# A change to a kernel

A Trainium2 kernel in Tile for eight cores. Each change is traced through the code before it is run; then its result is given, and at the end why.

## The reference

~~~python
import jax, jax.numpy as jnp
from jax import lax
import numpy as np
D_MODEL = 1024
BATCH = 1
SEQ = 1024
DEPTH = 1
GRID_W = 64
D_MIX = D_MODEL
D_CONV = D_MIX // 2
D_ATTN = D_MIX - D_CONV
HEAD_DIM = 64
N_HEADS = D_ATTN // HEAD_DIM
CONV_WIDTH = 31
NA_ROWS = 8
NA_COLS = 16
D_FF = -(-8 * D_MODEL // (3 * 256)) * 256
D_IN = 2 * D_CONV + 3 * D_ATTN
EPS = 1e-6
kernel_name = "hybrid_conformer_conv_neighbourhood_attn_block"
def rms_norm(x, g):
    xf = x.astype(jnp.float32)
    y = xf * lax.rsqrt(jnp.mean(xf * xf, axis=-1, keepdims=True) + EPS)
    return (y * g.astype(jnp.float32)).astype(x.dtype)
def layer_norm(x, g, b):
    xf = x.astype(jnp.float32)
    mu = jnp.mean(xf, axis=-1, keepdims=True)
    xc = xf - mu
    y = xc * lax.rsqrt(jnp.mean(xc * xc, axis=-1, keepdims=True) + EPS)
    return (y * g.astype(jnp.float32) + b.astype(jnp.float32)).astype(x.dtype)
def conformer_conv(a, gate, dw_kernel, dw_bias, ln_g, ln_b):
    u = a * jax.nn.sigmoid(gate)
    pad = CONV_WIDTH // 2
    y = lax.conv_general_dilated(
        u, dw_kernel[:, None, :], window_strides=(1,), padding=[(pad, pad)],
        dimension_numbers=("NWC", "WIO", "NWC"), feature_group_count=u.shape[-1])
    y = y + dw_bias
    y = layer_norm(y, ln_g, ln_b)
    return jax.nn.silu(y)
def neighbourhood_attention(q, k, v, rpb):
    B, S, H, Dh = q.shape
    rows = S // GRID_W
    kh = min(NA_ROWS, rows)
    kw = NA_COLS
    qg = q.reshape(B, rows, GRID_W, H, Dh)
    kg = k.reshape(B, rows, GRID_W, H, Dh)
    vg = v.reshape(B, rows, GRID_W, H, Dh)
    cols = jnp.arange(GRID_W)
    col_start = jnp.clip(cols - kw // 2, 0, GRID_W - kw)
    col_idx = col_start[:, None] + jnp.arange(kw)[None, :]
    col_bias_idx = col_idx - cols[:, None] + (NA_COLS - 1)
    scale = Dh ** -0.5
    def row_block(r):
        row_start = jnp.clip(r - kh // 2, 0, rows - kh)
        q_r = lax.dynamic_index_in_dim(qg, r, axis=1, keepdims=False)
        k_rows = lax.dynamic_slice_in_dim(kg, row_start, kh, axis=1)
        v_rows = lax.dynamic_slice_in_dim(vg, row_start, kh, axis=1)
        k_win = k_rows[:, :, col_idx]
        v_win = v_rows[:, :, col_idx]
        s = jnp.einsum("bqhd,brqchd->bhqrc", q_r, k_win,
                       preferred_element_type=jnp.float32) * scale
        row_bias_idx = row_start + jnp.arange(kh) - r + (NA_ROWS - 1)
        bias = rpb[:, row_bias_idx][:, :, col_bias_idx]
        s = s + jnp.transpose(bias, (0, 2, 1, 3))[None].astype(jnp.float32)
        p = jax.nn.softmax(s, axis=(-2, -1))
        return jnp.einsum("bhqrc,brqchd->bqhd", p.astype(v_win.dtype), v_win)
    out = lax.map(row_block, jnp.arange(rows))
    return jnp.moveaxis(out, 0, 1).reshape(B, S, H * Dh)
def setup_float32(seed: int = 0) -> dict:
    key = jax.random.key(0)
    ks = jax.random.split(key, 16)
    f32 = jnp.float32
    n = lambda k, shape, s: (jax.random.normal(k, shape, f32) * s).astype(f32)
    return {
        "x": n(ks[0], (BATCH, SEQ, D_MODEL), 1.0),
        "norm1_g": 1.0 + n(ks[1], (DEPTH, D_MODEL), 0.02),
        "w_in": n(ks[2], (DEPTH, D_MODEL, D_IN), D_MODEL ** -0.5),
        "q_norm_g": 1.0 + n(ks[3], (DEPTH, HEAD_DIM), 0.02),
        "k_norm_g": 1.0 + n(ks[4], (DEPTH, HEAD_DIM), 0.02),
        "rpb": n(ks[5], (DEPTH, N_HEADS, 2 * NA_ROWS - 1, 2 * NA_COLS - 1), 0.1),
        "dw_kernel": n(ks[6], (DEPTH, CONV_WIDTH, D_CONV), CONV_WIDTH ** -0.5),
        "dw_bias": n(ks[7], (DEPTH, D_CONV), 0.02),
        "conv_ln_g": 1.0 + n(ks[8], (DEPTH, D_CONV), 0.02),
        "conv_ln_b": n(ks[9], (DEPTH, D_CONV), 0.02),
        "w_out": n(ks[10], (DEPTH, D_MIX, D_MODEL), D_MIX ** -0.5),
        "norm2_g": 1.0 + n(ks[11], (DEPTH, D_MODEL), 0.02),
        "w_gate": n(ks[12], (DEPTH, D_MODEL, D_FF), D_MODEL ** -0.5),
        "w_up": n(ks[13], (DEPTH, D_MODEL, D_FF), D_MODEL ** -0.5),
        "w_down": n(ks[14], (DEPTH, D_FF, D_MODEL), D_FF ** -0.5),
    }
def reference_float32(x, norm1_g, w_in, q_norm_g, k_norm_g, rpb, dw_kernel, dw_bias,
              conv_ln_g, conv_ln_b, w_out, norm2_g, w_gate, w_up, w_down):
    B, S, _ = x.shape
    splits = [D_CONV, 2 * D_CONV, 2 * D_CONV + D_ATTN, 2 * D_CONV + 2 * D_ATTN]
    for l in range(DEPTH):
        h = rms_norm(x, norm1_g[l])
        z = h @ w_in[l]
        a, gate, q, k, v = jnp.split(z, splits, axis=-1)
        conv_out = conformer_conv(a, gate, dw_kernel[l], dw_bias[l],
                                  conv_ln_g[l], conv_ln_b[l])
        q = rms_norm(q.reshape(B, S, N_HEADS, HEAD_DIM), q_norm_g[l])
        k = rms_norm(k.reshape(B, S, N_HEADS, HEAD_DIM), k_norm_g[l])
        v = v.reshape(B, S, N_HEADS, HEAD_DIM)
        attn_out = neighbourhood_attention(q, k, v, rpb[l])
        mix = jnp.concatenate([conv_out, attn_out], axis=-1)
        x = x + mix @ w_out[l]
        h = rms_norm(x, norm2_g[l])
        x = x + (jax.nn.silu(h @ w_gate[l]) * (h @ w_up[l])) @ w_down[l]
    return x
_drawn_inputs = setup_float32
def setup_float32(seed=0):
    import zlib
    import numpy as np
    out = dict(_drawn_inputs(seed))
    spreads = {}
    factors = {'norm1_g': 5.151,
     'q_norm_g': 8.0,
     'k_norm_g': 8.0,
     'rpb': 5.783,
     'dw_bias': 11.391,
     'conv_ln_g': 19.796,
     'conv_ln_b': 19.197,
     'norm2_g': 4.093}
    for name, (base, spread) in spreads.items():
        noise = np.random.default_rng([zlib.crc32(name.encode()), seed]).standard_normal(out[name].shape)
        drawn = base * np.exp(spread * noise) if base else spread * noise
        out[name] = __import__('jax').numpy.asarray(drawn.astype(out[name].dtype))
    for name, factor in factors.items():
        out[name] = (out[name] * factor).astype(out[name].dtype)
    return out
def setup_inputs():
    return {k: jnp.asarray(v).astype(jnp.bfloat16) for k, v in setup_float32(0).items()}
def reference(**inputs):
    out = reference_float32(**{k: v.astype(jnp.float32) for k, v in inputs.items()})
    return jax.tree.map(lambda v: v.astype(jnp.bfloat16), out)
~~~

## The kernel

This version passes the check below.

~~~python
import numpy as np
import ml_dtypes
import concourse.bass as bass
from concourse import mybir
from concourse.libnrt import (
    PhysicalAddress,
    get_dma_mask_from_physical,
    logical_to_physical_core_id,
)
G = [list(range(8))]
BF = mybir.dt.bfloat16
F32 = mybir.dt.float32
ACT = mybir.ActivationFunctionType
ALU = mybir.AluOpType
AX = mybir.AxisListType
POOL = mybir.EngineType.Pool
SP = mybir.EngineType.SP
AE = mybir.EngineType.Activation
EPS = 1e-6
NEG = -1e30
def input_shard_spec():
    every = ("core_a", "core_b", "hbm")
    return {
        "rpb": (None, every, None, None),
        "dw_kernel": (None, None, every),
        "dw_bias": (None, every),
        "w_gate": (None, None, "hbm"),
        "w_up": (None, None, "hbm"),
        "w_down": (None, None, "hbm"),
    }
def phys(arm, r):
    lg = arm.logical
    return logical_to_physical_core_id(lg - lg % 8 + r, arm.node_id_4 & 1, trn_type="TRN2")
def route(arm, r):
    dst = phys(arm, r)
    pa = PhysicalAddress.from_phys(dst, node_id=arm.node_id_4)
    return dict(
        pid=pa.pnc,
        routing_id=arm.pa.rid,
        dma_engine_mask=get_dma_mask_from_physical(arm.pa.phys, dst),
    )
def n_inc(arm, src, dst):
    return bin(get_dma_mask_from_physical(phys(arm, src), phys(arm, dst))).count("1")
def bc(ap, dims):
    return bass.AP(tensor=ap.tensor, offset=ap.offset, ap=[list(ap.ap[0])] + [list(d) for d in dims])
def constants():
    ident = np.eye(128, dtype=np.float32)
    p = np.arange(128)
    jbig = (p[:, None] + np.arange(248)[None, :] == 183).astype(np.float32)
    blk = (p[:, None] // 64 == p[None, :] // 64).astype(np.float32)
    i2 = (p[:, None] % 64 == np.arange(64)[None, :]).astype(np.float32)
    qr, qc = p // 8, p % 8
    st = np.clip(qr - 4, 0, 8)
    kr = np.arange(16)
    row = np.where((kr[None] >= st[:, None]) & (kr[None] < st[:, None] + 8), 0.0, NEG)
    u = np.arange(24)
    col = np.where((u[None] >= qc[:, None]) & (u[None] <= qc[:, None] + 15), 0.0, NEG)
    rest = np.concatenate([jbig, blk, i2, row, col], axis=1).astype(np.float32)
    return ident.astype(ml_dtypes.bfloat16), rest.astype(ml_dtypes.bfloat16)
def kernel(tc, ins, outs):
    nc = tc.nc
    x, w_in, out = ins["x"][0], ins["w_in"][0], outs[0][0]
    c_ident, c_rest = constants()
    d_ident = nc.inline_tensor(c_ident, name="c_ident")
    d_rest = nc.inline_tensor(c_rest, name="c_rest")
    with tc.sbuf_pool(name="sb", bufs=1) as sb, tc.psum_pool(name="ps", bufs=4) as psA, \
            tc.psum_pool(name="pt", bufs=2) as psB, tc.psum_pool(name="pa", bufs=2) as psC, \
            tc.sbuf_pool(name="wk", bufs=2) as wk:
        early_cm = tc.sbuf_pool(name="early", bufs=1)
        early = early_cm.__enter__()
        def E(shape, dt, name):
            return early.tile(shape, dt, name=name)
        def T(shape, dt, name):
            return sb.tile(shape, dt, name=name)
        def PA(shape, dt, name):
            return psA.tile(shape, dt, name=name, tag="a")
        def PB(shape, dt, name):
            return psB.tile(shape, dt, name=name, tag="b")
        def PC(shape, dt, name):
            return psC.tile(shape, dt, name=name, tag="c")
        ident = T([128, 128], BF, "ident")
        rest = T([128, 248 + 128 + 64 + 16 + 24], BF, "rest")
        jbig, blk1 = rest[:, 0:248], rest[:, 248:376]
        i2, rowm, colm = rest[:, 376:440], rest[:, 440:456], rest[:, 456:480]
        xt = [E([128, 1024], BF, f"xt{j}") for j in range(8)]
        win = E([128, 8, 5, 64], BF, "win")
        prg = T([8, 128], BF, "prg")
        prm = T([53, 128], BF, "prm")
        f2 = T([128, 24], BF, "f2")
        wo = T([128, 8, 1024], BF, "wo")
        xown = T([128, 1024], BF, "xown")
        wg = T([128, 8, 1408], BF, "wg")
        wu = T([128, 8, 1408], BF, "wu")
        hT = E([128, 8, 1024], BF, "hT")
        mixc = T([128, 4, 128], BF, "mixc")
        mixa = T([128, 4, 128], BF, "mixa")
        x2res = T([128, 2, 512], BF, "x2res")
        h2o = T([128, 8, 128], BF, "h2o")
        h2p = T([128, 8, 128], BF, "h2p")
        rp2 = T([128, 128], F32, "rp2")
        act = T([128, 11, 256], BF, "act")
        actp = T([128, 11, 256], BF, "actp")
        fin = T([128, 8, 1024], BF, "fin")
        ACTP = [(0, 4), (4, 8), (8, 11)]
        with tc.collective(
            replica_groups=G,
            shared_outs=[mixc[:], mixa[:], x2res[:], h2p[:], rp2[:], actp[:], fin[:]],
            sems=11,
        ) as cc:
            s_c, s_a, s_h, s_x, s_r = cc.sems[0:5]
            s_act = cc.sems[5:8]
            s_f = cc.sems[8:11]
            xv = x.rearrange("(r cb c) d -> cb r c d", r=16, cb=8)
            wiv = w_in.rearrange("(k p) (g n) -> p k g n", p=128, g=5)
            def ld(o, i):
                return nc.sync.dma_start(out=o, in_=i)
            def ldw(g):
                ld(win[:, :, g, :], wiv[:, :, g, bass.ds(pid * 64, 64)])
            ld(xt[0][:], xv[0])
            nc.scalar.dma_start(out=ident[:], in_=d_ident[:, :])
            nc.scalar.dma_start(out=prg[:], in_=ins["norm1_g"][0].rearrange("(k p) -> k p", p=128))
            nc.scalar.preload_act_table_set("natural_log_exp_and_others")
            ld(xt[1][:], xv[1])
            pid = nc.sync.partition_id()
            ldw(0)
            ldw(1)
            ld(xt[2][:], xv[2])
            ld(xt[3][:], xv[3])
            ldw(2)
            ldw(3)
            ld(xt[4][:], xv[4])
            ld(xt[5][:], xv[5])
            ld(xt[6][:], xv[6])
            ld(xt[7][:], xv[7])
            ldw(4)
            par = nc.sync.snap(pid % 2)
            opar = nc.sync.snap(1 - par)
            nc.vector.memset(prm[:], 0.0)
            nc.vector.memset(f2[:], 0.0)
            def ldq(o, i):
                return nc.gpsimd.dma_start(out=o, in_=i)
            ldq(rest[:], d_rest[:, :])
            rp = ins["rpb"][0, 0]
            ldq(f2[0:120, :], bass.AP(tensor=rp.tensor, offset=rp.offset, ap=[[31, 15], [1, 8], [1, 24]]))
            for h in range(2):
                ldq(prm[0:1, 64 * h:64 * h + 64], ins["q_norm_g" if h == 0 else "k_norm_g"][:, :])
                ldq(prm[1:2, 64 * h:64 * h + 64], ins["dw_bias"][:, :])
            ldq(prm[2 + 2:2 + 33, 0:64], ins["dw_kernel"][0])
            ldq(prm[2 + 1:2 + 32, 64:128], ins["dw_kernel"][0])
            ldq(prm[36:44, :], ins["norm2_g"][0].rearrange("(k p) -> k p", p=128))
            for i, nm in enumerate(("conv_ln_g", "conv_ln_b")):
                ldq(prm[44 + 4 * i:48 + 4 * i, :], ins[nm][0].rearrange("(r a p) -> a r p", r=8, a=4))
            wov = ins["w_out"][0].rearrange("(h r a p) n -> h a r p n", h=2, r=8, a=4)
            for h in range(2):
                for a in range(4):
                    ld(wo[:, 4 * h + a, :], wov[h, a])
            ld(xown[:], x.rearrange("(p c) d -> c p d", c=8)[bass.ds(pid, 1)].squeeze(0))
            gv = ins["w_gate"][0].rearrange("(k p) n -> p k n", p=128)
            uv = ins["w_up"][0].rearrange("(k p) n -> p k n", p=128)
            FFC = [(0, 256), (256, 640), (640, 1024), (1024, 1408)]
            def ld_ff(c):
                lo, hi = FFC[c]
                ld(wg[:, :, lo:hi], gv[:, :, lo:hi])
                ld(wu[:, :, lo:hi], uv[:, :, lo:hi])
            def ld_ff_after(c):
                lo = FFC[c][0]
                nc.gpsimd.memset(wg[0:1, 0, lo:lo + 2], 0.0)
                nc.gpsimd.memset(wu[0:1, 0, lo:lo + 2], 0.0)
                ld_ff(c)
            ld_ff(0)
            epsb = T([128, 1], F32, "epsb")
            nc.vector.memset(epsb[:], EPS)
            avg = T([128, 128], BF, "avg")
            nc.vector.memset(avg[:], 1.0 / 512)
            ones_v = T([128, 8, 128], BF, "ones_v")
            nc.vector.memset(ones_v[:, :, 64:128], 1.0)
            qT = T([128, 1024], BF, "qT")
            kT = T([128, 1024], BF, "kT")
            nc.vector.memset(qT[64:128, :], 0.0)
            nc.vector.memset(kT[64:128, :], 0.0)
            U = T([128, 528], BF, "U")
            nc.vector.memset(U[:, 0:8], 0.0)
            nc.vector.memset(U[:, 520:528], 0.0)
            gcol = T([128, 8], F32, "gcol")
            pcol = T([128, 53], F32, "pcol")
            ssq = T([128, 8], F32, "ssq")
            lnx = T([128, 8], F32, "lnx")
            rx = T([128, 8], F32, "rx")
            rxb = T([128, 8], BF, "rxb")
            ecol = T([128, 8], BF, "ecol")
            gq = T([128, 1], F32, "gq")
            gk = T([128, 1], F32, "gk")
            M = T([128, 17, 2, 64], BF, "M")
            kp = T([128, 34], BF, "kp")
            bedge = T([128, 3, 128], BF, "bedge")
            bint = T([128, 3, 128], BF, "bint")
            def xtile(j):
                pt = PB([128, 8, 128], BF, f"xT{j}")
                for k in range(8):
                    nc.tensor.transpose(pt[:, k, :], xt[j][:, 128 * k:128 * k + 128], ident[:])
                nc.vector.tensor_copy(out=hT[:, :, 128 * j:128 * j + 128], in_=pt[:])
            def xsq(j):
                sq = wk.tile([128, 1024], BF, name=f"sq{j}", tag="sq", bufs=1)
                nc.scalar.activation(sq[:], xt[j][:], ACT.Square, accum_out=ssq[:, j:j + 1])
            def xgram(j, pg):
                for k in range(8):
                    hs = hT[:, k, 128 * j:128 * j + 128]
                    nc.tensor.matmul(pg[:], lhsT=hs, rhs=hs, start=(k == 0), stop=(k == 7))
            def xdiag(j, pg):
                dg = wk.tile([128, 128], BF, name=f"dg{j}", tag="dg", bufs=1)
                nc.vector.scalar_tensor_tensor(dg[:], pg[:], 1.0, ident[:], ALU.mult, ALU.mult,
                                               accum_out=ssq[:, j:j + 1])
            def stats(h):
                c = slice(4 * h, 4 * h + 4)
                nc.scalar.activation(lnx[:, c], ssq[:, c], ACT.Ln, bias=epsb[:], scale=1.0 / 1024)
                nc.scalar.activation(rx[:, c], lnx[:, c], ACT.Exp, scale=-0.5)
                nc.vector.tensor_scalar(ecol[:, c], ssq[:, c], 64 * EPS / 1024, 64 * EPS * EPS, ALU.mult, ALU.add)
                nc.vector.tensor_copy(out=rxb[:, c], in_=rx[:, c])
            def z_mm(pz, g, h, c0=0, c1=512):
                for k in range(8):
                    nc.tensor.matmul(
                        pz[:, c0:c1], lhsT=win[:, k, g:g + 2, :].rearrange("p a b -> p (a b)"),
                        rhs=hT[:, k, 512 * h + c0:512 * h + c1], start=(k == 0), stop=(k == 7))
            def qk_sq(h, pz):
                sq = wk.tile([128, 512], BF, name=f"qsq{h}", tag="qsq")
                nc.scalar.activation(sq[:], pz[:], ACT.Square)
                return sq
            def qk_ss(h, sq):
                pss = (PA if h == 0 else PB)([128, 512], F32, f"qss{h}")
                nc.tensor.matmul(pss[:], lhsT=blk1, rhs=sq[:], start=True, stop=False)
                for j in range(4):
                    nc.tensor.matmul(pss[:, 128 * j:128 * j + 128], lhsT=bc(ecol[:, 4 * h + j:4 * h + j + 1], [(0, 128)]),
                                     rhs=ident[:], start=False, stop=(j == 3))
                return pss
            def qk_rs(h, pss):
                R = wk.tile([128, 512], F32, name=f"qR{h}", tag="f512", bufs=4)
                nc.scalar.activation(R[:], pss[:], ACT.Ln, scale=1.0 / 64)
                nc.scalar.activation(R[:], R[:], ACT.Exp, scale=-0.5)
                return R
            def qk_ap(h, pz, R):
                sl = slice(512 * h, 512 * h + 512)
                nc.vector.scalar_tensor_tensor(qT[0:64, sl], pz[0:64, :], gq[0:64, :], R[0:64, :], ALU.mult, ALU.mult)
                nc.vector.scalar_tensor_tensor(kT[0:64, sl], pz[64:128, :], gk[64:128, :], R[64:128, :], ALU.mult, ALU.mult)
            def r_bcast(h, defer=False, eng="act"):
                pR = PC([128, 4, 128], F32, f"pR{h}")
                for j in range(4):
                    nc.tensor.matmul(pR[:, j, :], lhsT=bc(rxb[:, 4 * h + j:4 * h + j + 1], [(0, 128)]),
                                     rhs=ident[:], start=True, stop=True)
                def copy():
                    Rs = wk.tile([128, 512], F32, name=f"Rs{h}", tag="f512", bufs=4)
                    if eng == "act":
                        nc.scalar.activation(Rs[:], pR[:].rearrange("p a b -> p (a b)"), ACT.Copy)
                    else:
                        nc.vector.tensor_copy(out=Rs[:], in_=pR[:].rearrange("p a b -> p (a b)"))
                    return Rs
                return copy if defer else copy()
            def ag_pre(h, pz, Rs, defer=False):
                zn = wk.tile([128, 512], F32, name=f"zn{h}", tag="f512", bufs=4)
                nc.vector.tensor_tensor(zn[:], pz[:], Rs[:], ALU.mult)
                e = wk.tile([64, 512], F32, name=f"sg{h}", tag="sg")
                nc.vector.tensor_scalar(e[:], zn[64:128, :], -43.0, None, ALU.max)
                def sig():
                    nc.scalar.activation(e[:], e[:], ACT.Exp, scale=-1.0)
                    nc.scalar.activation(e[:], e[:], ACT.Ln, bias=1.0)
                    nc.scalar.activation(e[:], e[:], ACT.Exp, scale=-1.0)
                if defer:
                    sig.tile = e
                    return zn, sig
                sig()
                return zn, e
            def ag_post(h, zn, e):
                av = zn[0:64, :].rearrange("p (cb r c t) -> p t cb r c", cb=4, r=16, t=2)
                rv = e[:].rearrange("p (cb r c t) -> p t cb r c", cb=4, r=16, t=2)
                for t in range(2):
                    uv_ = U[64 * t:64 * t + 64, 8:520].rearrange("p (r cb c) -> p cb r c", r=16, cb=8)
                    nc.vector.tensor_tensor(uv_[:, 4 * h:4 * h + 4], av[:, t], rv[:, t], ALU.mult)
            def z_v(h):
                pv = PB([128, 4, 64], F32, f"zv{h}")
                for j in range(4):
                    for k in range(8):
                        nc.tensor.matmul(
                            pv[:, j, :], lhsT=hT[:, k, 512 * h + 128 * j:512 * h + 128 * j + 128],
                            rhs=win[:, k, 4, :], start=(k == 0), stop=(k == 7))
                nc.vector.tensor_tensor(ones_v[:, 4 * h:4 * h + 4, 0:64], pv[:],
                                        bc(rx[:, 4 * h:4 * h + 4], [(1, 4), (0, 64)]), ALU.mult)
            srca = T([64, 8, 128], BF, "srca")
            po = [None, None]
            live = {}
            def attn_s(j):
                lo, hi = max(j - 1, 0), min(j + 2, 8)
                n = hi - lo
                s = PA([128, 384], F32, f"s{j}")
                nc.tensor.matmul(s[:, 0:128 * n], lhsT=qT[:, 128 * j:128 * j + 128],
                                 rhs=kT[:, 128 * lo:128 * hi], start=True, stop=True)
                bt = bint[:] if 0 < j < 7 else (bedge[:, 1:3] if j == 0 else bedge[:, 0:2])
                nm = wk.tile([128, 1], F32, name=f"nm{j}", tag="nm", bufs=3)
                sb_ = wk.tile([128, 384], F32, name=f"sb{j}", tag="sbias", bufs=3)
                nc.vector.tensor_tensor_reduce(sb_[:, 0:128 * n], s[:, 0:128 * n], bt.rearrange("p a b -> p (a b)"),
                                               scale=-1.0, scalar=3e38, op0=ALU.add, op1=ALU.min, accum_out=nm[:])
                p = wk.tile([128, 384], BF, name=f"p{j}", tag="p", bufs=3)
                nc.scalar.activation(p[:, 0:128 * n], sb_[:, 0:128 * n], ACT.Exp, bias=nm[:], scale=-1.0)
                live[j] = (p, lo, n)
            def attn_t(j):
                p, lo, n = live[j]
                pt = PB([128, 3, 128], BF, f"pT{j}")
                for b in range(n):
                    nc.tensor.transpose(pt[:, b, :], p[:, 128 * b:128 * b + 128], ident[:])
                ptb = wk.tile([128, 3, 128], BF, name=f"ptb{j}", tag="ptb")
                nc.vector.tensor_copy(out=ptb[:, 0:n], in_=pt[:, 0:n])
                live[j] = (ptb, lo, n)
            def attn_v(j):
                ptb, lo, n = live[j]
                h, i = j // 4, j % 4
                if i == 0:
                    po[h] = PC([128, 4, 128], F32, f"po{h}")
                for b in range(n):
                    nc.tensor.matmul(po[h][:, i, :], lhsT=ones_v[:, lo + b, :], rhs=ptb[:, b, :],
                                     start=(b == 0), stop=(b == n - 1))
            def attn_r(h):
                rc = wk.tile([64, 512], F32, name=f"orc{h}", tag="sg")
                nc.scalar.activation(rc[:], po[h][64:128].rearrange("p a b -> p (a b)"), ACT.Ln)
                nc.scalar.activation(rc[:], rc[:], ACT.Exp, scale=-1.0)
                return rc
            def attn_w(h, rc):
                nc.vector.tensor_tensor(
                    srca[:].rearrange("p c (r b) -> p b r c", b=8)[:, 4 * h:4 * h + 4],
                    po[h][0:64].rearrange("p b (r c) -> p b r c", c=8),
                    rc[:].rearrange("p (b r c) -> p b r c", b=4, c=8), ALU.mult)
            def win_scale(eng, g0, g1):
                for k in range(8):
                    eng.tensor_scalar(win[:, k, g0:g1], win[:, k, g0:g1], gcol[:, k:k + 1], 1.0, ALU.mult, ALU.mult)
            ENG = mybir.EngineType
            with tc.manual_schedule(engines={ENG.PE, ENG.Activation, ENG.DVE, ENG.Pool, ENG.SP}):
                pw = PC([128, 128], F32, "pw")
                def warm(n):
                    for _ in range(n):
                        nc.tensor.matmul(pw[:], lhsT=avg[:], rhs=avg[:], start=True, stop=True)
                warm(22)
                pp = PC([128, 64], BF, "pp")
                xtile(0)
                xsq(0)
                nc.tensor.transpose(pp[:, 56:64], prg[:, :], ident[0:8, 0:8])
                nc.vector.tensor_copy(out=gcol[:], in_=pp[:, 56:64])
                xtile(1)
                xsq(1)
                win_scale(nc.vector, 0, 2)
                warm(14)
                pza0 = PA([128, 512], F32, "zag0")
                z_mm(pza0, 0, 0, 0, 256)
                xtile(2)
                xsq(2)
                xtile(3)
                xsq(3)
                win_scale(nc.gpsimd, 2, 4)
                win_scale(nc.gpsimd, 4, 5)
                stats(0)
                z_mm(pza0, 0, 0, 256, 512)
                Rs0 = r_bcast(0, eng="dve")
                xtile(4)
                xsq(4)
                zn0, e0 = ag_pre(0, pza0, Rs0, defer=True)
                xtile(5)
                xsq(5)
                xsq(6)
                nc.tensor.transpose(pp[:, 0:53], prm[:, :], ident[0:53, 0:53])
                nc.vector.tensor_copy(out=pcol[:], in_=pp[:, 0:53])
                nc.vector.tensor_scalar(gq[:], pcol[:, 0:1], 0.125, None, ALU.mult)
                nc.vector.tensor_copy(out=gk[:], in_=pcol[:, 0:1])
                nc.gpsimd.tensor_copy(out=kp[:], in_=pcol[:, 2:36])
                for t in range(2):
                    kv = kp[:].rearrange("p (d t) -> p d t", t=2)[:, :, 1 - t]
                    nc.gpsimd.tensor_tensor(
                        M[:, :, t, :], bc(i2, [(0, 17), (1, 64)]),
                        bc(kv, [(2, 17), (0, 64)]), ALU.mult)
                pzq0 = PA([128, 512], F32, "zqk0")
                z_mm(pzq0, 2, 0)
                xtile(6)
                xsq(7)
                stats(1)
                e0()
                xtile(7)
                pza1 = PA([128, 512], F32, "zag1")
                z_mm(pza1, 0, 1, 0, 256)
                Rs1 = r_bcast(1, eng="dve")
                z_mm(pza1, 0, 1, 256, 512)
                pb = PC([128, 16, 24], F32, "pb")
                for kr in range(16):
                    nc.tensor.matmul(pb[:, kr, :], lhsT=jbig[:, 120 - 8 * kr:248 - 8 * kr], rhs=f2[:], start=True, stop=True)
                ag_post(0, zn0, e0.tile)
                zn1, e1 = ag_pre(1, pza1, Rs1, defer=True)
                for b in range(3):
                    nc.vector.tensor_tensor(
                        bedge[:, b, :].rearrange("p (r c) -> p r c", r=16),
                        pb[:, :, 8 * b:8 * b + 8], bc(rowm, [(1, 16), (0, 8)]), ALU.add)
                for b in range(3):
                    nc.vector.tensor_tensor(
                        bint[:, b, :].rearrange("p (r c) -> p r c", r=16),
                        bedge[:, b, :].rearrange("p (r c) -> p r c", r=16),
                        bc(colm[:, 8 * b:8 * b + 8], [(0, 16), (1, 8)]), ALU.add)
                sq0 = qk_sq(0, pzq0)
                z_v(0)
                pss0 = qk_ss(0, sq0)
                e1()
                pzq1 = PA([128, 512], F32, "zqk1")
                z_mm(pzq1, 2, 1)
                ag_post(1, zn1, e1.tile)
                qk_ap(0, pzq0, qk_rs(0, pss0))
                sq1 = qk_sq(1, pzq1)
                srcc = T([64, 8, 128], BF, "srcc")
                pcs = [PC([128, 256], F32, "pc0"), None]
                def conv(h, d0, d1):
                    if pcs[h] is None:
                        pcs[h] = PC([128, 256], F32, f"pc{h}")
                    for d in range(d0, d1):
                        nc.tensor.matmul(pcs[h][:], lhsT=M[:, d].rearrange("p a b -> p (a b)"),
                                         rhs=U[:, d + 256 * h:d + 256 * h + 256], start=(d == 0), stop=(d == 16))
                def conv_out(h):
                    for t in range(2):
                        nc.scalar.activation(
                            srcc[:].rearrange("p (c t) m -> p t m c", t=2)[:, t, 64 * h:64 * h + 64],
                            pcs[h][64 * t:64 * t + 64, :].rearrange("p (m c) -> p m c", c=4),
                            ACT.Identity, bias=pcol[64 * t:64 * t + 64, 1:2])
                conv(0, 0, 8)
                pss1 = qk_ss(1, sq1)
                conv(0, 8, 13)
                r1 = qk_rs(1, pss1)
                attn_s(0)
                conv(0, 13, 17)
                attn_s(1)
                qk_ap(1, pzq1, r1)
                conv(1, 0, 5)
                attn_t(0)
                conv_out(0)
                conv(1, 5, 9)
                attn_t(1)
                conv(1, 9, 13)
                attn_s(2)
                conv(1, 13, 17)
                conv_out(1)
                inc = cc.remote_dma_broadcast_einops(
                    mixc[:], srcc[:], remote_sem=s_c, rearrange="R (a p) S t -> S (R p) a t", sizes=dict(a=4, p=16))
                cc.wait_inc(s_c, inc, acquire=[mixc[:]])
                ld_ff_after(1)
                attn_v(0)
                attn_s(3)
                attn_v(1)
                attn_s(4)
                attn_t(2)
                attn_s(5)
                z_v(1)
                attn_v(2)
                attn_t(3)
                early_cm.__exit__(None, None, None)
                late_cm = tc.sbuf_pool(name="late", bufs=1, reuse_waits="tile")
                late = late_cm.__enter__()
                wd = late.tile([128, 22, 512], BF, name="wd")
                dv = ins["w_down"][0].rearrange("(h k p) n -> h p k n", h=2, p=128)
                pm = PA([128, 128], F32, "pm")
                for a in range(4):
                    nc.tensor.matmul(pm[:], lhsT=avg[:], rhs=mixc[:, a, :], start=(a == 0), stop=(a == 3))
                xc = T([128, 4, 128], BF, "xc")
                nc.vector.tensor_tensor(xc[:], mixc[:], bc(pm[:], [(0, 4), (1, 128)]), ALU.subtract)
                xq = T([128, 4, 128], BF, "xq")
                nc.scalar.activation(xq[:], xc[:], ACT.Square)
                xg = T([128, 4, 128], F32, "xg")
                for a in range(4):
                    nc.gpsimd.tensor_scalar(xg[:, a], xc[:, a], pcol[:, 44 + a:45 + a], 1.0, ALU.mult, ALU.mult)
                attn_s(6)
                attn_v(3)
                attn_t(4)
                pvv = PA([128, 2, 128], F32, "pvv")
                def warm2(n):
                    for _ in range(n):
                        nc.tensor.matmul(pvv[:, 1], lhsT=avg[:], rhs=avg[:], start=True, stop=True)
                for a in range(4):
                    nc.tensor.matmul(pvv[:, 0], lhsT=avg[:], rhs=xq[:, a, :], start=(a == 0), stop=(a == 3))
                lnr = T([128, 128], F32, "lnr")
                nc.scalar.activation(lnr[:], pvv[:, 0], ACT.Ln, bias=epsb[:])
                nc.scalar.activation(lnr[:], lnr[:], ACT.Exp, scale=-0.5)
                attn_s(7)
                attn_v(4)
                yc = T([128, 4, 128], F32, "yc")
                ey = T([128, 4, 128], F32, "ey")
                cs = T([128, 4, 128], BF, "cs")
                def ln_y(h):
                    hs = slice(2 * h, 2 * h + 2)
                    nc.vector.tensor_tensor(yc[:, hs], xg[:, hs], bc(lnr[:], [(0, 2), (1, 128)]), ALU.mult)
                    for a in range(2 * h, 2 * h + 2):
                        nc.vector.tensor_scalar(ey[:, a], yc[:, a], pcol[:, 48 + a:49 + a], -43.0, ALU.add, ALU.max)
                def ln_e(h):
                    hs = slice(2 * h, 2 * h + 2)
                    nc.scalar.activation(ey[:, hs], ey[:, hs], ACT.Exp, scale=-1.0)
                    nc.scalar.activation(ey[:, hs], ey[:, hs], ACT.Ln, bias=1.0)
                    nc.scalar.activation(ey[:, hs], ey[:, hs], ACT.Exp, scale=-1.0)
                def ln_c(h):
                    for a in range(2 * h, 2 * h + 2):
                        nc.vector.scalar_tensor_tensor(cs[:, a], yc[:, a], pcol[:, 48 + a:49 + a], ey[:, a],
                                                       ALU.add, ALU.mult)
                attn_t(5)
                warm2(3)
                attn_t(6)
                warm2(3)
                attn_v(5)
                ln_y(0)
                attn_t(7)
                warm2(3)
                attn_v(6)
                warm2(8)
                attn_v(7)
                rc0 = attn_r(0)
                ln_e(0)
                ln_y(1)
                attn_w(0, rc0)
                rc1 = attn_r(1)
                ln_c(0)
                attn_w(1, rc1)
                inc = cc.remote_dma_broadcast_einops(
                    mixa[:], srca[:], remote_sem=s_a, rearrange="R (a p) S t -> S (R p) a t", sizes=dict(a=4, p=16))
                cc.wait_inc(s_a, inc, acquire=[mixa[:]])
                ld_ff_after(2)
                ln_e(1)
                ln_c(1)
                x2 = T([128, 1024], BF, "x2")
                px = [PA([128, 512], F32, f"px{i}") for i in range(2)]
                for i in range(2):
                    nc.tensor.matmul(px[i][:], lhsT=ident[:], rhs=xown[:, 512 * i:512 * i + 512], start=True, stop=False)
                def wout(i, cols):
                    for c in cols:
                        src = cs[:, c, :] if c < 4 else mixa[:, c - 4, :]
                        nc.tensor.matmul(px[i][:], lhsT=src, rhs=wo[:, c, 512 * i:512 * i + 512],
                                         start=False, stop=(c == 3))
                ssq2 = T([128, 2], F32, "ssq2")
                ph = PB([128, 8, 128], BF, "ph")
                def tr(i):
                    for k in range(4 * i, 4 * i + 4):
                        nc.tensor.transpose(ph[:, k, :], x2[:, 128 * k:128 * k + 128], ident[:])
                def h2(i):
                    ks = slice(4 * i, 4 * i + 4)
                    nc.vector.tensor_tensor(h2o[:, ks], ph[:, ks], bc(pcol[:, 36 + 4 * i:40 + 4 * i], [(1, 4), (0, 128)]), ALU.mult)
                def sq2(i):
                    sq = wk.tile([128, 512], BF, name=f"x2sq{i}", tag="qsq")
                    nc.scalar.activation(sq[:], x2[:, 512 * i:512 * i + 512], ACT.Square, accum_out=ssq2[:, i:i + 1])
                pgu = [None] * 11
                def up(b, s, hh, k0=0, k1=8):
                    if pgu[b] is None:
                        pgu[b] = PA([128, 2, 2, 128], F32, f"gu{b}")
                    for w, wt in enumerate((wg, wu)):
                        for k in range(k0, k1):
                            nc.tensor.matmul(pgu[b][:, w, s, :], lhsT=wt[:, k, 128 * b:128 * b + 128],
                                             rhs=hh[:, k, :], start=(k == 0 and (k1 == 8 or w == 0)),
                                             stop=(k == 7 and (k0 == 0 or w == 1)))
                warm2(14)
                wout(0, (0, 1))
                wout(1, (0, 1))
                warm2(4)
                wout(0, (4, 5, 6, 7, 2, 3))
                nc.vector.tensor_copy(out=x2[:, 0:512], in_=px[0][:])
                wout(1, (4, 5, 6, 7))
                tr(0)
                h2(0)
                wout(1, (2, 3))
                nc.scalar.activation(x2[:, 512:1024], px[1][:], ACT.Copy)
                up(0, 0, h2o, 0, 4)
                tr(1)
                h2(1)
                up(1, 0, h2o, 0, 4)
                sq2(0)
                sq2(1)
                ss = T([128, 1], F32, "ss")
                nc.vector.tensor_tensor(ss[:], ssq2[:, 0:1], ssq2[:, 1:2], ALU.add)
                r2l = T([128, 1], F32, "r2l")
                nc.scalar.activation(r2l[:], ss[:], ACT.Ln, bias=epsb[:], scale=1.0 / 1024)
                r2 = T([128, 1], BF, "r2")
                nc.scalar.activation(r2[:], r2l[:], ACT.Exp, scale=-0.5)
                RR = T([128, 256], F32, "RR")
                for arm in tc.SwitchCoreId([POOL], n=128):
                    me = arm.logical % 8
                    p_, o_ = me & 1, me ^ 1
                    cc.remote_dma(h2p[:], h2o[:], remote_sem=s_h, **route(arm, o_))
                    cc.remote_dma(x2res[:, 0, :], x2[:, 512 * p_:512 * p_ + 512], remote_sem=s_x, **route(arm, me))
                    cc.remote_dma(x2res[:, 1, :], x2[:, 512 - 512 * p_:1024 - 512 * p_], remote_sem=s_x, **route(arm, o_))
                cc.wait_inc(s_h, 16, acquire=[h2p[:]])
                cc.wait_inc(s_x, 32, acquire=[x2res[:]])
                up(2, 0, h2o, 0, 4)
                up(0, 0, h2o, 4, 8)
                up(1, 0, h2o, 4, 8)
                up(2, 0, h2o, 4, 8)
                pR2 = PB([128, 128], F32, "pR2")
                nc.tensor.matmul(pR2[:], lhsT=bc(r2[:], [(0, 128)]), rhs=ident[:], start=True, stop=True)
                nc.scalar.activation(RR[:, 0:128], pR2[:], ACT.Copy)
                for arm in tc.SwitchCoreId([POOL], n=128):
                    me = arm.logical % 8
                    cc.remote_dma(rp2[:], RR[:, 0:128], remote_sem=s_r, **route(arm, me ^ 1))
                cc.wait_inc(s_r, 16, acquire=[rp2[:]])
                ld_ff_after(3)
                nc.gpsimd.memset(wd[0:1, 0, 0:2], 0.0)
                nc.gpsimd.memset(wd[0:1, 11, 0:2], 0.0)
                ld(wd[:, 0:11, :], dv[bass.ds(par, 1)].squeeze(0))
                ld(wd[:, 11:22, :], dv[bass.ds(opar, 1)].squeeze(0))
                nc.scalar.preload_act_table_set("silu_and_others")
                up(3, 0, h2o)
                nc.vector.tensor_copy(out=RR[:, 128:256], in_=rp2[:])
                def act_block(b):
                    gr = wk.tile([128, 256], F32, name=f"gr{b}", tag="gr")
                    nc.vector.tensor_tensor(gr[:], pgu[b][:, 0].rearrange("p a b -> p (a b)"), RR[:], ALU.mult)
                    nc.scalar.activation(gr[:], gr[:], ACT.Silu)
                    ur = wk.tile([128, 256], F32, name=f"ur{b}", tag="ur")
                    nc.vector.tensor_tensor(ur[:], pgu[b][:, 1].rearrange("p a b -> p (a b)"), RR[:], ALU.mult)
                    nc.vector.tensor_tensor(act[:, b, :], ur[:], gr[:], ALU.mult)
                for ci, (b0, b1) in enumerate(ACTP):
                    for b in range(b0, b1):
                        if pgu[b] is None:
                            up(b, 0, h2o)
                        up(b, 1, h2p)
                        act_block(b)
                    for arm in tc.SwitchCoreId([POOL], n=128):
                        me = arm.logical % 8
                        cc.remote_dma(actp[:, b0:b1, :], act[:, b0:b1, :], remote_sem=s_act[ci], **route(arm, me ^ 1))
                    cc.wait_inc(s_act[ci], 16, acquire=[actp[:, b0:b1, :]])
                res = T([128, 2, 512], BF, "res")
                ov = out.rearrange("(p j) d -> p j d", j=8)
                for f, (s, c0, c1) in enumerate(((0, 0, 512), (1, 0, 256), (1, 256, 512))):
                    pd = PC([128, c1 - c0], F32, f"pd{f}")
                    for b in range(22):
                        src = act[:, b, 128 * s:128 * s + 128] if b < 11 else actp[:, b - 11, 128 - 128 * s:256 - 128 * s]
                        nc.tensor.matmul(pd[:], lhsT=src, rhs=wd[:, b, c0:c1], start=(b == 0), stop=(b == 21))
                    nc.vector.tensor_tensor(res[:, s, c0:c1], pd[:], x2res[:, s, c0:c1], ALU.add)
                    for arm in tc.SwitchCoreId([POOL, SP], n=128):
                        me = arm.logical % 8
                        o = 512 * (me & 1)
                        if me != 0:
                            cc.remote_dma(fin[:, me ^ s, o + c0:o + c1], res[:, s, c0:c1],
                                          remote_sem=s_f[f], **route(arm, 0))
                        else:
                            nc.sync.dma_start(out=ov[:, s, c0:c1], in_=res[:, s, c0:c1])
                            view = [fin[:, r ^ s, 512 * (r & 1) + c0:512 * (r & 1) + c1] for r in range(1, 8)]
                            cc.wait_inc(s_f[f], sum(n_inc(arm, r, 0) for r in range(1, 8)), acquire=view)
                            for js, cl in ((slice(2 + s, 8, 2), 0), (slice(1 - s, 8, 2), 512)):
                                nc.sync.dma_start(out=ov[:, js, cl + c0:cl + c1], in_=fin[:, js, cl + c0:cl + c1])
            late_cm.__exit__(None, None, None)
~~~

## The check

Each version is built for the chip and then run in the instruction-level simulator with its race detector on. The run must end, and the outputs must be finite and agree with the reference within bounds. A version can fail by a data race, a semaphore race, a deadlock, NaN or inf, wrong values, a read of memory that it has not written, or a refusal by the build. The simulator fills memory that was never written with NaN and refuses most reads of bytes that still belong to an earlier tile. Tile gives a tile its slot at its first write; tiles of one tag take their slots in the order in which the code first writes them, while other ready work may be reordered; a deadlock over slots is found when the kernel is built.

## Change 1, to the kernel above

~~~diff
--- before.py
+++ after.py
@@ -298,13 +298,18 @@
                 nc.vector.tensor_tensor_reduce(sb_[:, 0:128 * n], s[:, 0:128 * n], bt.rearrange("p a b -> p (a b)"),
                                                scale=-1.0, scalar=3e38, op0=ALU.add, op1=ALU.min, accum_out=nm[:])
                 p = wk.tile([128, 384], BF, name=f"p{j}", tag="p", bufs=3)
-                nc.scalar.activation(p[:, 0:128 * n], sb_[:, 0:128 * n], ACT.Exp, bias=nm[:], scale=-1.0)
-                live[j] = (p, lo, n)
+                den = wk.tile([128, 1], F32, name=f"den{j}", tag="den", bufs=3)
+                nc.scalar.activation(p[:, 0:128 * n], sb_[:, 0:128 * n], ACT.Exp, bias=nm[:], scale=-1.0,
+                                     accum_out=den[:])
+                live[j] = (p, lo, n, den)
             def attn_t(j):
-                p, lo, n = live[j]
-                pt = PB([128, 3, 128], BF, f"pT{j}")
+                p, lo, n, den = live[j]
+                nc.vector.reciprocal(den[:], den[:])
+                dg = wk.tile([128, 128], BF, name=f"dg{j}", tag="dg")
+                nc.vector.tensor_scalar(dg[:], ident[:], den[:], None, ALU.mult)
+                pt = PB([128, 3, 128], F32, f"pT{j}")
                 for b in range(n):
-                    nc.tensor.transpose(pt[:, b, :], p[:, 128 * b:128 * b + 128], ident[:])
+                    nc.tensor.matmul(pt[:, b, :], lhsT=p[:, 128 * b:128 * b + 128], rhs=dg[:], start=True, stop=True)
                 ptb = wk.tile([128, 3, 128], BF, name=f"ptb{j}", tag="ptb")
                 nc.vector.tensor_copy(out=ptb[:, 0:n], in_=pt[:, 0:n])
                 live[j] = (ptb, lo, n)
@@ -316,16 +321,11 @@
                 for b in range(n):
                     nc.tensor.matmul(po[h][:, i, :], lhsT=ones_v[:, lo + b, :], rhs=ptb[:, b, :],
                                      start=(b == 0), stop=(b == n - 1))
-            def attn_r(h):
-                rc = wk.tile([64, 512], F32, name=f"orc{h}", tag="sg")
-                nc.scalar.activation(rc[:], po[h][64:128].rearrange("p a b -> p (a b)"), ACT.Ln)
-                nc.scalar.activation(rc[:], rc[:], ACT.Exp, scale=-1.0)
-                return rc
-            def attn_w(h, rc):
-                nc.vector.tensor_tensor(
-                    srca[:].rearrange("p c (r b) -> p b r c", b=8)[:, 4 * h:4 * h + 4],
-                    po[h][0:64].rearrange("p b (r c) -> p b r c", c=8),
-                    rc[:].rearrange("p (b r c) -> p b r c", b=4, c=8), ALU.mult)
+            def attn_w(b0, b1):
+                h, i = b0 // 4, b0 % 4
+                nc.vector.tensor_copy(
+                    out=srca[:].rearrange("p c (r b) -> p b r c", b=8)[:, b0:b1],
+                    in_=po[h][0:64, i:i + b1 - b0].rearrange("p b (r c) -> p b r c", c=8))
             def win_scale(eng, g0, g1):
                 for k in range(8):
                     eng.tensor_scalar(win[:, k, g0:g1], win[:, k, g0:g1], gcol[:, k:k + 1], 1.0, ALU.mult, ALU.mult)
@@ -498,27 +498,25 @@
                                                        ALU.add, ALU.mult)
                 attn_t(5)
                 warm2(3)
+                ln_y(0)
                 attn_t(6)
                 warm2(3)
                 attn_v(5)
-                ln_y(0)
+                ln_e(0)
                 attn_t(7)
                 warm2(3)
                 attn_v(6)
                 warm2(8)
                 attn_v(7)
-                rc0 = attn_r(0)
-                ln_e(0)
+                attn_w(0, 4)
                 ln_y(1)
-                attn_w(0, rc0)
-                rc1 = attn_r(1)
+                ln_e(1)
+                attn_w(4, 8)
                 ln_c(0)
-                attn_w(1, rc1)
                 inc = cc.remote_dma_broadcast_einops(
                     mixa[:], srca[:], remote_sem=s_a, rearrange="R (a p) S t -> S (R p) a t", sizes=dict(a=4, p=16))
                 cc.wait_inc(s_a, inc, acquire=[mixa[:]])
                 ld_ff_after(2)
-                ln_e(1)
                 ln_c(1)
                 x2 = T([128, 1024], BF, "x2")
                 px = [PA([128, 512], F32, f"px{i}") for i in range(2)]
~~~

### Trace

1. Hunks in order.
 - `attn_s`: new tile `den` (wk, tag "den", F32 [128,1], bufs=3) as `accum_out` of the Exp; `live[j]` becomes a 4-tuple.
 - `attn_t`: in-place reciprocal of `den`; new tile `dg` (wk, tag "dg", BF [128,128], pool default 2 slots); `pt` becomes F32; the transposes become matmuls against `dg`.
 - `attn_r` is removed with its "sg" tile `orc{h}`; `attn_w` becomes a DVE copy from `po` into `srca`.
 - Main sequence: `ln_y(0)` moves up one place, `ln_e(0)` moves before `attn_t(7)`, `ln_e(1)` before the `mixa` broadcast; the two `attn_w` calls take block ranges.

2. Is `den` the right sum and fully written? The `tensor_tensor_reduce` gives `sb_ = -(s+bias)` and `nm = min(sb_) = -max`. Exp with scale -1 and bias `nm` is exp(s+bias-max), over `0:128 * n`. For j=0, n=2: 256 columns; j=3, n=3: 384; j=7, lo=6, hi=8, n=2: 256. Masked entries have `sb_` near 1e30 and give 0. At least the maximum gives 1, so `den` ≥ 1 and the reciprocal is finite. The accumulator output must start fresh: the kernel's `xsq` writes `ssq[:, j:j+1]` through `accum_out` with no memset before it, and `stats` takes that value as one row's sum of squares, so each instruction yields its own sum. The Trainium skill's ScalarE activation-table page says the accumulator adds fp32 results along the free dim, so `den` is not summed from rounded bf16 values.

3. Does the 4-tuple break a consumer? `attn_t` unpacks four and stores `live[j] = (ptb, lo, n)`; `attn_v` unpacks three. Each `attn_v(j)` follows `attn_t(j)` in the sequence: t0,t1 then v0,v1; t2 then v2; t7 then v6,v7. The names match.

4. Matmul algebra. `lhsT=p[:, 128b:...]` is [128 queries, 128 keys], and `rhs=dg` is diag(1/den) over queries. Output [key, query] = p[query,key]/den[query], the transposed layout that `attn_v` wants. Both operands are bf16 in SBUF at partition 0, and the output is F32 in PSUM, which is what an ordinary matmul writes. The reciprocal rounded to bf16 in `dg` costs one extra rounding of about 2^-9, comparable with the rounding into `ptb`. The products then go through `po` in fp32. No large value error results.

5. PSUM space and flags for `pt`. F32 [128,3,128] is 1536 bytes, within the 2048-byte bank; tag "b" keeps two slots and was already bank-sized by `xT`, so 4+2+2 = 8 banks stands. The three matmuls each use `start=True` in the same bank. The PSUM page says the first-matmul flag clears bits over the whole bank but not data, and no group stays open across b, so columns 0:128 keep their values when b=1 clears. The copy reads `pt[:, 0:n]`, exactly what was written.

6. DVE read-after-write: reciprocal writes `den`, and the next DVE instruction reads `den` as its per-partition scalar. The VectorE page warns that precisely this pair reads stale data without a semaphore. Both are accesses to one Tile tile, so the dependency tracking of tile accesses emits the wait; `ln_y` already needs the same kind of order between `yc` and `ey`. The scalar is F32 [128,1], all operands start at partition 0, and only one SBUF tensor input exists, so the two-input quadrant hang cannot arise. The `None` before `ALU.mult` is a form used in `gq`, there with an immediate; a pointer scalar in place of the immediate is a permitted operand form on that engine.

7. Tag "dg" already appears in `xdiag` with `bufs=1`. Can the sizes or buffer counts conflict? `xdiag` is defined, but the main sequence calls only `xtile` and `xsq`; its `wk.tile` never executes. Names `dg0..dg7` are therefore unique.

8. Slots by hand. "den" and "p", three each: s0,s1 take slots 0,1; s2 takes slot 2; s3 needs slot 0, released by t0's `dg` build and matmuls, before it in the code. s4 needs t1, done earlier. s5 (slot 2) needs t2, which stands directly before it. s6 needs t3; s7 needs t4; both precede. "dg", two slots: dg2 needs the matmuls of t0; dg7 needs those of t5. All releases come earlier in code.
 "sg" now holds only sg0 and sg1, so dropping `orc` removes waits and adds none.

9. Cross-engine cycle around `attn_t(0)`? ACT order: `qk_rs(1)`, Exp s0, Exp s1, `conv_out(0)`. DVE order: reduce s0, reduce s1, `qk_ap(1)`, reciprocal den0, dg0, ptb0. PE: s0, conv(0,13,17), s1, conv(1,0,5), pT0 matmuls. dg0 needs only ACT's Exp s0, earlier than anything depending on pT0; ptb0 needs PE, which waits for dg0. At the middle, t3: Exp s3 is long issued. At the end, t7: Exp s7 precedes `ln_e(0)` on ACT, and `ln_e(0)` needs `ln_y(0)`, on DVE before the t6 operations. No edge points backwards.

10. The moved layer-norm pieces. `ln_y(0)` reads `xg` and `lnr`, both written before `attn_s(7)`. `ln_e(0)` follows it. `ln_y(1)` precedes `ln_e(1)`; `ln_c(0)` follows `ln_e(0)`; `ln_c(1)` follows `ln_e(1)`. Each half still sees max, then Exp/Ln/Exp, then multiply. `cs` is read only by `wout`, later.

11. `attn_w` indices. `attn_w(0,4)`: h=0, i=0, source `po[0][0:64, 0:4]` → [64,4,16,8]. `attn_w(4,8)`: h=1, i=0, source `po[1][0:64, 0:4]`, destination b=4:8 of `p b r c`. Shapes agree, and all of `srca` is filled before the broadcast that reads it. Does the copy collide with PE in a bank? po0 is in one PC slot and po1 in the other; `attn_w(4,8)` depends on v7. The removed ACT reads of `po[h][64:128]` leave only DVE as reader. Rows 64..127 are written and unread, which is harmless.

12. Space. Added: dg 2×256 bytes plus three tiny `den` slots, about 0.6 KiB. A rough total of constants, early and wk tiles is about 197 KiB of 208, so there is room.

13. Weighing: no step ended in a fault. The riskiest new access is the read of `den` by `tensor_scalar(dg[:], ident[:], den[:], ...)` right after the in-place `nc.vector.reciprocal(den[:], den[:])`; it is closed by both naming the same tracked tile, with `accum_out=den[:]` writing all 128 rows first. A smaller residue is builder acceptance of a pointer scalar with no second op. The forecast is a pass.

Verdict before the run: it passes the check (chance of passing: 90 in 100).

### Result

The version passed the check.

## Why change 1 passed

A near version gave wrong values:

~~~text
AssertionError: relative error 4.672355e-01 > 2e-2
assert 0.46723548833297945 < 0.02
~~~

From that version to this one:

~~~diff
--- before.py
+++ after.py
@@ -518,5 +518,4 @@
                 cc.wait_inc(s_a, inc, acquire=[mixa[:]])
                 ld_ff_after(2)
-                ln_e(1)
                 ln_c(1)
                 x2 = T([128, 1024], BF, "x2")
~~~

The easiest place to break was the moved `ln_e(1)`. `ln_e` overwrites `ey[:, hs]` in place with Exp, Ln with `bias=1.0`, and Exp: the sigmoid of what it finds. It is not idempotent, so each half must pass through it exactly once between `ln_y` and `ln_c`. That rule comes from the code.

In the passing version `ln_y(1)` writes the clamped input, the single `ln_e(1)` before `attn_w(4, 8)` turns it into a sigmoid, and `ln_c(1)` multiplies by it.

The near version differs by one line only: a second `ln_e(1)` after `ld_ff_after(2)`. Half 1, blocks 2 and 3 of `ey`, then held the sigmoid of a sigmoid, which stays between 0.5 and about 0.73 whatever the input. The convolution's SiLU was wrong in half its channel blocks, and `wout` carried that into the output: finite values, ordered accesses and relative error 4.672355e-01 against 2e-2. Tile's ordering cannot object, since a second in-place pass is a legal dependency.

The new softmax normalisation holds because `accum_out=den[:]` writes all 128 rows, and the diagonal is built from that same tile's reciprocal before the matmuls.

The trace in hindsight. The forecast was right. Step 10 decided it: each half sees max, then one Exp/Ln/Exp, then the multiply. It traced the order but did not ask what a repeated call would do, which is what the near run shows.

Step 1, "`ln_y(0)` moves up one place": it moves past three calls, `attn_t(6)`, `warm2(3)` and `attn_v(5)`. Step 6, "precisely this pair": the VectorE page's measured writer of the scalar is `tensor_reduce`, not a reciprocal; the hazard is of the same kind. Step 4, "one extra rounding": there are two, since the old copy moved values already in bf16 into `ptb` unchanged, while the new one also rounds an fp32 product there; each is at most 2^-8 relative, and the pass shows both fit the bound.

The space total in step 12 recounts to about 197 KiB. The pass settles step 13's doubt whether the build takes a pointer scalar with no second operation, and step 2's inference, drawn from `xsq`, that each accumulator output starts fresh. Both are settled for this check only; a chip run is not run.

To carry over. When a change moves a call that rewrites its tile in place, as `ln_e(1)` does here, check that the old call is gone and count the calls between the producer and the consumer of each half.
